# A change to a kernel

A Trainium2 kernel in raw Bass. Each change is traced through the code before it is run; then its result is given, and at the end why.

## The inputs

From the reference program:

~~~python
D_MODEL = 1024
BATCH = 1
SEQ = 128
DEPTH = 1
DEC_BATCH = 1
DEC_SEQ = 512
PAST_LEN = 128
GRID_W = 64
HR = 4
DK_R = 128
DV_R = 128
RET_CHUNK = 64
HG = 4
DK_G = 64
DV_G = 128
GATE_RANK = 16
GLA_TAU = 16.0
GLA_CHUNK = 16
MIX_W = HR * DV_R + HG * DV_G
IN_SIZES = (HR * DK_R, HR * DK_R, HR * DV_R, HR * DV_R,
            HG * DK_G, HG * DK_G, HG * DV_G, HG * DV_G,
            GATE_RANK, GATE_RANK)
IN_COLS = sum(IN_SIZES)
N_GROUPS = 4
EXPERTS_PER_GROUP = 8
N_EXPERTS = N_GROUPS * EXPERTS_PER_GROUP
TOP_K_INNER = 2
D_EXPERT = 256
ROPE_BASE = 10000.0
EPS = 1e-6
kernel_name = 'hybrid_retention_gla_hmoe_diffusion_step'
~~~

The reference program's inputs, by name, type and shape:

~~~text
x_prompt: float32 [1, 128, 1024]
x_sample: float32 [1, 512, 1024]
state_ret_fwd: float32 [1, 1, 4, 128, 128]
state_ret_bwd: float32 [1, 1, 4, 128, 128]
state_gla_fwd: float32 [1, 1, 4, 64, 128]
state_gla_bwd: float32 [1, 1, 4, 64, 128]
c: float32 [1, 1024]
c_ctx: float32 [1024]
w_ada: float32 [1, 1024, 6144]
b_ada: float32 [1, 6144]
norm1_w: float32 [1, 1024]
w_in: float32 [1, 1024, 3616]
ret_decay_fwd: float32 [1, 4]
ret_decay_bwd: float32 [1, 4]
ret_norm_w: float32 [1, 512]
gla_gate_w_fwd: float32 [1, 16, 256]
gla_gate_b_fwd: float32 [1, 256]
gla_gate_w_bwd: float32 [1, 16, 256]
gla_gate_b_bwd: float32 [1, 256]
gla_norm_w: float32 [1, 512]
w_out: float32 [1, 1024, 1024]
norm2_w: float32 [1, 1024]
router_group_w: float32 [1, 1024, 4]
router_group_b: float32 [1, 4]
router_expert_w: float32 [1, 1024, 32]
router_expert_b: float32 [1, 32]
expert_w_gate: float32 [1, 32, 1024, 256]
expert_w_up: float32 [1, 32, 1024, 256]
expert_w_down: float32 [1, 32, 256, 1024]
final_norm_w: float32 [1024]
~~~

## The kernel

This version passes the check below. Parts that the changes do not touch are left out, as marked.

~~~python
from contextlib import ExitStack
import concourse.bass as bass
from concourse import mybir
P = 128
D = 1024
KC = D // P
N_LAT = 512
N_CTX = 128
T = N_LAT + N_CTX
TILES = T // P
CTX = TILES - 1
LT = N_LAT // P
HEADS = 4
GLA_DK = 64
GRID_W = 64
RANK = 16
NE = 32
NG = 4
EPG = NE // NG
DE = 256
FC = DE // P
SLOTS = 64
MAX_OVER = 19
BLOCKS = NE + MAX_OVER
EPS = 1e-6
ITEM = 256
UNIT = KC * ITEM
RING = 4
STRIP = N_LAT + N_LAT - P
LEVELS = [64, 32, 16, 8, 4, 2, 1]
LEV_TILES = [(0, 2), (2, 4), (4, 5)]
IN_COLS = 3616
POOL_TILES = 1
IN_ITEMS = [("gq", 2048, 256), ("gk", 2304, 256), ("glr", 3584, 32),
# ... lines 35 to 37 left out
CARRY_AFTER = 12
LEVEL_AFTER = 4
C_IDENT, C_ROT, C_COS, C_SIN, C_MASK = 0, 128, 256, 768, 1280
C_ONES = C_MASK + 7 * P
C_TRI = C_ONES + P
C_IOTA = C_TRI + P
C_TOK = C_IOTA + 64 + 9
C_POS = C_TOK + TILES
C_ONE = C_POS + 2
C_END = C_ONE + 1
R_RELF, R_RELB, R_TF, R_TB = 0, STRIP, 2 * STRIP, 2 * STRIP + N_LAT
R_END = 2 * STRIP + 2 * N_LAT
# ... lines 50 to 52 left out
ALU = mybir.AluOpType
ACT = mybir.ActivationFunctionType
AX = mybir.AxisListType.X
class Steps:
    def __init__(self, sem, order):
        self.sem, self.order, self.n = sem, list(order), 0
    def done(self, ins, key):
        assert self.order[self.n] == key, (self.order[self.n], key)
        self.n += 1
        ins.then_inc(self.sem, 1)
    def wait(self, eng, key):
        eng.wait_ge(self.sem, self.order.index(key) + 1)
def rots_after(i, c):
    seq = [(i, c) for i in range(3, 7) for c in range(2)] + [(7, 0)]
    return seq[seq.index((i, c)) - 1] if (i, c) in seq[1:] else None
def rest_after(i):
    return [0, 1] if i == 0 else [i + 1]
def sums_after(i):
    return {0: [], 2: [], 3: rest_after(1), 4: rest_after(2) + rest_after(3)}.get(i, rest_after(i - 1))
def plan_loads():
    loads = [("ada", m, i) for m in range(2) for i in range(4)]
    for i in range(len(IN_ITEMS)):
        loads += [("in", i)] + [("rest", r) for r in rest_after(i)]
    return loads + [("out", n) for n in range(D // ITEM)]
# ... lines 77 to 79 left out
    for i, (name, _, w) in enumerate(IN_ITEMS):
# ... lines 81 to 105 left out
def plan_outputs():
    order = [("o", "g", "ctx"), ("rs", "ctx"), ("rkT",), ("o", "g", 0), ("rs", 0, 0), ("rs", 0, 1), ("T", "g", "ctx"),
             ("o", "g", 1), ("rs", 0, 2), ("rs", 0, 3), ("T", "g", 0), ("modT",),
             ("o", "g", 2), ("rst", 0), ("rst", 1), ("T", "g", 1),
             ("o", "g", 3), ("T", "g", 2), ("o", "r", "ctx")] + [("rs", 1, s) for s in range(LT)]
    order += [("T", "g", 3), ("o", "r", 0)]
    for h in range(1, HEADS):
        order += [("rs", h + 1, s) for s in range(LT) if h + 1 < HEADS] + [("T", "r", "ctx" if h == 1 else h - 2), ("o", "r", h)]
    order += [("T", "r", 2), ("T", "r", 3)]
    return [(job, job[1:] if job[0] in "oT" else None) for job in order]
BLOCKS_OUT = [block for job, block in plan_outputs() if job[0] == "o"]
def build(nc, inp, outs):
# ... lines 118 to 121 left out
    JOBS, LOADS = plan_banks(), plan_loads()
# ... lines 123 to 125 left out
    with ExitStack() as ctx:
        def sb(name, shape, dt=F32):
            return ctx.enter_context(nc.sbuf_tensor(name, shape, dt))
        def sem(name):
            return ctx.enter_context(nc.semaphore(name))
        mod_dram = nc.dram_tensor("mod_rows", (2, 6 * D), F32).ap()
        hn_dram = nc.dram_tensor("hn_rows", (T, D), F32).ap()
        ys_dram = nc.dram_tensor("expert_rows", (BLOCKS * SLOTS, D), F32).ap()
        W = sb("weights", [P, 6 * UNIT])
        X = sb("x_rows", [P, TILES, D])
        H = sb("h_cols", [P, KC * T])
        Q = sb("qkv_gates", [P, 3 * KC * T])
        G = sb("attention", [P, 5 * 4 * T])
        ident = sb("ident", [P, P])
        r_used = [0]
        def rs(*shape):
            n = 1
            for v in shape:
                n *= v
            ap = G[:, 5 * D + r_used[0]:5 * D + r_used[0] + n]
            r_used[0] += n
            return ap if len(shape) == 1 else ap.rearrange("p (a b) -> p a b", a=shape[0]) if len(shape) == 2 else \
                ap.rearrange("p (a b c) -> p a b c", a=shape[0], b=shape[1])
# ... lines 149 to 155 left out
        S = sb("small", [P, 1000])
        at = [0]
        def small(*shape):
            n = 1
            for v in shape:
                n *= v
            ap = S[:, at[0]:at[0] + n]
            at[0] += n
            if len(shape) == 2:
                ap = ap.rearrange("p (a b) -> p a b", a=shape[0])
            if len(shape) == 3:
                ap = ap.rearrange("p (a b c) -> p a b c", a=shape[0], b=shape[1])
            return ap
# ... lines 169 to 221 left out
        exb = [Q[:, 0:3 * UNIT], Q[:, 3 * UNIT:6 * UNIT], W[:, 0:3 * UNIT], W[:, 3 * UNIT:6 * UNIT]]
        exd = [v[:, 2 * UNIT:3 * UNIT].rearrange("p (j n) -> p j n", j=FC) for v in exb]
        xg = [H[0:SLOTS, n * D:(n + 1) * D] for n in range(4)]
        xte = [H[:, 4 * D + n * 512:4 * D + (n + 1) * 512].rearrange("p (k s) -> p k s", k=KC) for n in range(2)]
        exgu = [v[:, 0:2 * UNIT].rearrange("p (a k f) -> p a k f", a=2, k=KC) for v in exb]
        yb = [G[:, 3 * D + n * 512:3 * D + (n + 1) * 512] for n in range(2)]
        sil = [G[:, D + n * P:D + (n + 1) * P] for n in range(2)]
        hid = [G[:, D + (2 + n) * P:D + (3 + n) * P] for n in range(2)]
        hidT = [G[:, D + (4 + n) * P:D + (5 + n) * P].rearrange("p (j s) -> p j s", j=FC) for n in range(2)]
        yp = [[Q[:, (2 * t + k) * D:(2 * t + k + 1) * D] for k in range(2)] for t in range(TILES)]
        yo = [W[:, t * D:(t + 1) * D] for t in range(TILES)]
# ... lines 233 to 252 left out
        bank = [ctx.enter_context(nc.psum_tensor(f"bank{n}", [P, 512], F32)) for n in range(8)]
        mod_ps = bank[7]
        filled = [sem(f"bank{n}_filled") for n in range(NB1)]
        drained = [sem(f"bank{n}_drained") for n in range(NB1)]
        def where(job):
            n = job_at[job]
            return n % NB1, n // NB1
        def bk(job):
            return bank[where(job)[0]]
        def is_filled(eng, job):
            b, turn = where(job)
            eng.wait_ge(filled[b], turn + 1)
        def is_drained(eng, job):
            b, turn = where(job)
            eng.wait_ge(drained[b], turn + 1)
        def drains(ins, job):
            ins.then_inc(drained[where(job)[0]], 1)
# ... lines 270 to 283 left out
        NL = len(LEVELS)
# ... lines 285 to 366 left out
        def load_ready(eng, n):
            eng.wait_ge(landed[n % RING], 16 * (n // RING + 1))
# ... lines 369 to 372 left out
        sil_ready, hid_ready, y_filled = sem("silu_ready"), sem("hidden_ready"), sem("expert_done")
        hid_turned, hidT_ready, y_ready = sem("hidden_turned"), sem("hidden_turned_ready"), sem("expert_rows_ready")
        ys_written = [sem(f"expert_rows_written{n}") for n in range(2)]
        ov_gu_landed, ov_dn_landed = sem("overflow_gate_up_landed"), sem("overflow_down_landed")
# ... lines 377 to 391 left out
            def load_gate_up(e, b, s):
                sp.dma_start(exb[b][:, 0:UNIT], ewg_v[bass.ds(e * P, P), :]).then_inc(s, 16)
                sp.dma_start(exb[b][:, UNIT:2 * UNIT], ewu_v[bass.ds(e * P, P), :]).then_inc(s, 16)
            def load_down(e, b, s):
                sp.dma_start(exd[b], ewd_v[bass.ds(e, 1)].rearrange("e (j p) n -> p (e j) n", p=P)).then_inc(s, 16)
# ... lines 397 to 399 left out
            def mod_rows(m, dst):
                for cond in range(2):
                    sp.dma_start(dst[cond], mod_dram[cond:cond + 1, m * D:(m + 1) * D].partition_broadcast(P)).then_inc(s_bc, 16)
# ... lines 403 to 456 left out
        def _(pool):
            chain = [0]
            def link(ins):
                chain[0] += 1
                ins.then_inc(pool_chain, 1)
                pool.wait_ge(pool_chain, chain[0])
# ... lines 463 to 484 left out
            def root(ap, key, rkey):
                dve.wait(pool, key)
                pool_done(nc.gpsimd.tensor_tensor(ap, ap, power[:, 0:ap.shape[1]], ALU.pow), rkey)
# ... lines 488 to 491 left out
            def level_exponents(n):
# ... lines 493 to 496 left out
                shape = [P, 2, nb, h]
                ref = [v[0][:, :, :, 0, h - 1:h].to_broadcast(shape), v[1][:, :, :, 1, 0:1].to_broadcast(shape)]
                if n == 0:
                    dve.wait(pool, "cum")
# ... lines 501 to 507 left out
            for i, (name, _, w) in enumerate(IN_ITEMS):
# ... lines 509 to 514 left out
                if i == 7:
                    for half in range(2):
                        pool.dma_start(ys_dram[NE * SLOTS:, half * 512:(half + 1) * 512].rearrange("(b s) d -> s b d", s=SLOTS),
                                       zero.unsqueeze(1).to_broadcast([SLOTS, MAX_OVER, 512])).then_inc(s_zero, 16)
                if 7 <= i < 7 + HEADS:
                    h = i - 7
# ... lines 521 to 529 left out
                if i == CARRY_AFTER:
                    tb = [tot[:, 2 * d:2 * d + 2, :].unsqueeze(3).to_broadcast([P, 2, TILES, P]) for d in range(2)]
                    tv = [cum[:, d].rearrange("p g (t n) -> p g t n", n=P) for d in range(2)]
                    ov = [lx[:, a].rearrange("p g (t n) -> p g t n", n=P) for a in range(2)]
# ... lines 534 to 543 left out
            def scaled_queries(h):
                act.wait(pool, ("qtab", h))
                if h >= 1:
                    is_filled(pool, ("o", "r", h - 1))
                link(nc.gpsimd.tensor_tensor(qd[0], rqk[:, 0, h, 0:N_LAT], qtab[0], ALU.mult))
                pool_done(nc.gpsimd.tensor_tensor(qd[1], rqk[:, 0, h, 0:N_LAT], qtab[1], ALU.mult), ("qd", h))
# ... lines 550 to 556 left out
            def gather_block(col, b):
                nc.gpsimd.tensor_copy(idxc[b][:, :], idx[:, col]).then_inc(idxc_set, 1)
            def gather_rows(b, count):
                pool.wait_ge(idxc_set, count)
                pool.sem_inc(gathers_begun, 1)
                pool.indirect_dma_start(xg[b], None, hn_dram[:, :], bass.IndirectOffsetOnAxis(ap=idxc[b][:, :].bitcast(U32), axis=0)
                                        ).then_inc(xg_landed[b], 16)
# ... lines 564 to 602 left out
        def _(sc):
            chain = [0]
            def link(ins):
                chain[0] += 1
                ins.then_inc(act_chain, 1)
                sc.wait_ge(act_chain, chain[0])
            f = nc.scalar.activation
            for cond, v in enumerate((c_in[0], c_ctx)):
                sc.dma_start(cT[:, cond, :], v.rearrange("(p k) -> p k", k=KC)).then_inc(s_cond, 16)
            sc.dma_start(ident[:, :], consts[:, C_IDENT:C_IDENT + P]).then_inc(s_ident, 16)
            xs = x_sample.rearrange("a t d -> (a t) d")
            for t in range(TILES):
# ... lines 615 to 638 left out
            def query_tables(h):
                if h == 0:
                    dve.wait(sc, "qkB")
                else:
                    pool_s.wait(sc, ("qd", h - 1))
                link(f(qtab[0], tft[0], ACT.Exp, scale=lg[:, 0, h:h + 1]))
                act.done(f(qtab[1], tft[1], ACT.Exp, scale=lg[:, 1, h:h + 1]), ("qtab", h))
# ... lines 646 to 764 left out
            def turned_tokens(e, n, free):
                sc.wait_ge(xg_turned, e + 1)
                if free is not None:
                    sc.wait_ge(gu_filled, free)
                f(xte[n], bank[n][:, :].rearrange("p (k s) -> p k s", k=KC), ACT.Copy).then_inc(xte_ready, 1)
            def silu(e, n, free):
                sc.wait_ge(gu_filled, e + 1)
                if free is not None:
                    sc.wait_ge(hid_ready, free)
                f(sil[n], bank[2 + n][:, 0:P], ACT.Silu).then_inc(sil_ready, 1)
            def store_rows(e, n, row):
                sc.wait_ge(y_ready, e + 1)
                for half in range(2):
                    sc.dma_start(ys_dram[bass.ds(row, SLOTS), half * 512:(half + 1) * 512],
                                 yb[n][half * SLOTS:(half + 1) * SLOTS, :]).then_inc(ys_written[n], 16)
            def experts(it, first=False, last=False):
                for b in range(4):
                    e = 4 * it + b
                    if not (last and b == 3):
                        silu(e + 1, (b + 1) % 2, None if first and b == 0 else e)
                        turned_tokens(e + 2, b % 2, e + 1)
                    store_rows(e, b % 2, e * SLOTS)
# ... lines 787 to 791 left out
            turned_tokens(1, 1, None)
            experts(0, first=True)
            with sc.Fori(1, NE // 4 - 1) as it:
                experts(it)
            experts(NE // 4 - 1, last=True)
            dve.wait(sc, "dest")
            n_over = sc.value_load(over[0:1, 0:1], min_val=0, max_val=MAX_OVER)
# ... lines 799 to 814 left out
        def _(dv):
            chain = [0]
            def link(ins):
                chain[0] += 1
                ins.then_inc(dve_chain, 1)
                dv.wait_ge(dve_chain, chain[0])
            v = nc.vector
            def mean_square(out, total, n):
                return v.tensor_scalar(out, total, 1.0 / n, EPS, ALU.mult, ALU.add)
# ... lines 824 to 831 left out
            drains(v.tensor_tensor(mcol.rearrange("p (m a) k -> p m a k", m=2),
                                   bk(("mT",))[:, 0:32].rearrange("p (m k a) -> p m a k", m=2, a=2),
                                   bcol.unsqueeze(2).to_broadcast([P, 2, 2, KC]), ALU.add), ("mT",))
            is_drained(dv, ("mT",))
            dve.done(v.scalar_tensor_tensor(mcol[:, 2:4], mcol[:, 2:4], 1.0, n1col.unsqueeze(1).to_broadcast([P, 2, KC]),
                                            ALU.add, ALU.mult), "mcol")
            dve.wait(dv, "mcol")
# ... lines 839 to 851 left out
            def level_scores(n):
                for m, (t0, t1) in enumerate(LEV_TILES):
                    for a in range(2):
# ... lines 855 to 861 left out
                        else:
                            mask = masks[n - 1].bitcast(U32).unsqueeze(1).unsqueeze(1).to_broadcast([P, t1 - t0, 2, P])
                            if (m, a) == (0, 0):
                                is_drained(dv, ("lev", n - 1, 2, 1))
# ... lines 866 to 960 left out
            def pieces(b):
                return bk(("o", *b))[:, :].rearrange("p (a e) -> p a e", a=4)
            def centre(b):
                job, n = ("o", *b), BLOCKS_OUT.index(b)
                is_filled(dv, job)
                if n >= 2:
                    is_filled(dv, ("T", *BLOCKS_OUT[n - 2]))
                link(v.tensor_reduce(st1, pieces(b), AX, ALU.add))
                link(v.tensor_scalar(st1, st1, 1.0 / P, None, ALU.mult))
                dve.done(v.tensor_tensor(onorm[n % 2][:, :, :], pieces(b), st1.unsqueeze(2).to_broadcast([P, 4, P]), ALU.subtract),
                         ("cen", b))
                drains(v.memset(marks[:, n:n + 1], 0.0), job)
            def squares(b):
                act.wait(dv, ("sq", b))
                if BLOCKS_OUT.index(b):
                    dve.wait(dv, ("on", BLOCKS_OUT[BLOCKS_OUT.index(b) - 1]))
                link(v.tensor_reduce(st2, sq, AX, ALU.add))
                dve.done(mean_square(st2, st2, P), ("ms", b))
            def scaled(b):
                pool_s.wait(dv, ("rs", b))
                n = BLOCKS_OUT.index(b)
                o, roots = onorm[n % 2][:, :, :], st2.unsqueeze(2).to_broadcast([P, 4, P])
                if b[0] == "g":
                    if n >= 2:
                        is_filled(dv, ("T", *BLOCKS_OUT[n - 2]))
                    dve.done(v.tensor_tensor(o, pieces(b), roots, ALU.mult), ("on", b))
                    drains(v.memset(marks[:, n:n + 1], 0.0), ("o", *b))
                else:
                    dve.done(v.tensor_tensor(o, o, roots, ALU.mult), ("on", b))
# ... lines 990 to 1003 left out
            for job, b in plan_outputs():
                if job == ("o", "g", 0):
                    dv.wait_ge(mod_summed, 16)
                    dve.done(v.tensor_copy(modc, mod_ps[:, 0:64]), "modc")
                if job == ("modT",):
                    dv.wait_ge(s_mrow, 16 * 4)
# ... lines 1010 to 1031 left out
                elif job == ("rkT",):
                    is_filled(dv, job)
                    act.wait(dv, "wcol")
                    for d in range(2):
                        link(v.tensor_tensor(kdec[:, d], bk(job)[:, :].rearrange("p (h c) -> p h c", h=HEADS),
                                             wcol[:, d].unsqueeze(2).to_broadcast([P, HEADS, P]), ALU.mult))
                    drains(v.memset(st3[:, 1:2], 0.0), job)
                    dve.done(v.memset(st3[:, 2:3], 0.0), "kdec")
# ... lines 1040 to 1071 left out
                dve.done(v.tensor_tensor(o, mt[t % 2].rearrange("p (j k) -> p k j", k=KC),
                                         b2b[cond].rearrange("p (j k) -> p k j", k=KC), ALU.add), ("hn", t))
                if t >= 1:
                    job = ("lg", t - 1)
                    is_filled(dv, job)
                    drains(v.tensor_tensor(lgt[:, t - 1, :], bk(job)[:, 0:36], rbias, ALU.add), job)
            job = ("lg", CTX)
            is_filled(dv, job)
            drains(v.tensor_tensor(lgt[:, CTX, :], bk(job)[:, 0:36], rbias, ALU.add), job)
            is_drained(dv, job)
            def bc(ap, n):
                return ap.unsqueeze(2).to_broadcast([P, ap.shape[1], n])
            def iota(n, rows=TILES):
                return kiota[:, 0:n].unsqueeze(1).to_broadcast([P, rows, n])
            def first_max(x, n):
                m, eq, i = rs(TILES), rs(TILES, n), rs(TILES)
                link(v.tensor_reduce(m, x, AX, ALU.max))
                link(v.tensor_tensor(eq, x, bc(m, n), ALU.is_equal))
                link(v.scalar_tensor_tensor(eq, eq, -100.0, iota(n), ALU.mult, ALU.add))
                link(v.tensor_reduce(i, eq, AX, ALU.min))
                link(v.tensor_scalar(i, i, 100.0, None, ALU.add))
                link(v.tensor_tensor(eq, iota(n), bc(i, n), ALU.is_equal))
                return m, i, eq
            gl = lgt[:, :, 0:NG]
            gm, gi, g_hot = first_max(gl, NG)
            gd = rdiff[:, 0:TILES * NG].rearrange("p (t g) -> p t g", t=TILES)
            link(v.tensor_tensor(gd, gl, bc(gm, NG), ALU.subtract))
            em, es = rs(TILES, NG, EPG), rs(TILES, EPG)
            for t in range(TILES):
                ins = v.tensor_tensor(em[:, t], lgt[:, t, NG:].rearrange("p (g j) -> p g j", g=NG), bc(g_hot[:, t], EPG), ALU.mult)
            link(ins)
            for t in range(TILES):
                ins = v.tensor_reduce(es[:, t], em[:, t].rearrange("p g j -> p j g"), AX, ALU.add)
            link(ins)
            m1, i1, hot1 = first_max(es, EPG)
            es2 = rs(TILES, EPG)
            link(v.scalar_tensor_tensor(es2, hot1, -3.0e38, es, ALU.mult, ALU.add))
            m2, i2, _ = first_max(es2, EPG)
            dve.done(v.tensor_tensor(rdiff[:, TILES * NG:], m2, m1, ALU.subtract), "diffs")
            pk_e, hot = rs(2 * TILES), rs(2 * TILES, NE)
            for k, i in enumerate((i1, i2)):
                link(v.scalar_tensor_tensor(pk_e[:, k * TILES:(k + 1) * TILES], gi, float(EPG), i, ALU.mult, ALU.add))
            link(v.tensor_tensor(hot, iota(NE, 2 * TILES), bc(pk_e, NE), ALU.is_equal))
            dve.done(v.tensor_tensor(oo, hot[:, 0:TILES], hot[:, TILES:], ALU.add), "OO")
            job = ("pos",)
            is_filled(dv, job)
            place = rs(2 * TILES, NE)
            drains(v.tensor_copy(place, bk(job)[:, 0:2 * TILES * NE].rearrange("p (t e) -> p t e", e=NE)), job)
            is_drained(dv, job)
            for t in range(1, TILES):
                link(v.tensor_tensor(place[:, TILES + t], place[:, TILES + t], place[:, TILES + t - 1], ALU.add))
            link(v.tensor_tensor(place[:, 1:TILES], place[:, 1:TILES], place[:, TILES:2 * TILES - 1], ALU.add))
            count = place[:, 2 * TILES - 1]
            tmp = rs(2 * TILES, NE)
            for k in range(2):
                ks = slice(k * TILES, (k + 1) * TILES)
                link(v.tensor_tensor(tmp[:, ks], hot[:, ks], place[:, 0:TILES], ALU.mult))
            pk_p, q, slot = rs(2 * TILES), rs(2 * TILES), rs(2 * TILES)
            link(v.tensor_reduce(pk_p, tmp, AX, ALU.add))
            steps9 = kiota[:, 64:73]
            cmp9, n_ov, ov_end, ov_at = rs(NE, 9), rs(NE), rs(NE), rs(NE)
            link(v.tensor_tensor(cmp9, bc(count, 9), steps9.unsqueeze(1).to_broadcast([P, NE, 9]), ALU.is_gt))
            link(v.tensor_reduce(n_ov, cmp9, AX, ALU.add))
            link(v.tensor_tensor_scan(ov_end, kones[:, 0:NE], n_ov, 0.0, ALU.mult, ALU.add))
            link(v.tensor_tensor(ov_at, ov_end, n_ov, ALU.subtract))
            c2 = rs(2 * TILES, 9)
            link(v.tensor_tensor(c2, bc(pk_p, 9), steps9.unsqueeze(1).to_broadcast([P, 2 * TILES, 9]), ALU.is_ge))
            link(v.tensor_reduce(q, c2, AX, ALU.add))
            link(v.scalar_tensor_tensor(slot, q, -float(SLOTS), pk_p, ALU.mult, ALU.add))
            link(v.tensor_tensor(tmp, hot, ov_at.unsqueeze(1).to_broadcast([P, 2 * TILES, NE]), ALU.mult))
            va, blk, row = rs(2 * TILES), rs(2 * TILES), rs(2 * TILES)
            link(v.tensor_reduce(va, tmp, AX, ALU.add))
            link(v.tensor_tensor(va, va, q, ALU.add))
            link(v.scalar_tensor_tensor(va, va, float(NE - 1), pk_e, ALU.add, ALU.subtract))
            link(v.tensor_scalar(q, q, 1.0, None, ALU.min))
            link(v.tensor_tensor(va, va, q, ALU.mult))
            link(v.tensor_tensor(blk, va, pk_e, ALU.add))
            link(v.scalar_tensor_tensor(row, blk, float(SLOTS), slot, ALU.mult, ALU.add))
            link(v.tensor_tensor(oh_slot, iota(SLOTS, 2 * TILES), bc(slot, SLOTS), ALU.is_equal))
            link(v.tensor_tensor(oh_block, iota(BLOCKS, 2 * TILES), bc(blk, BLOCKS), ALU.is_equal))
            tok = kiota[:, C_TOK - C_IOTA:C_TOK - C_IOTA + TILES]
            for k in range(2):
                ks = slice(k * TILES, (k + 1) * TILES)
                ins = v.tensor_tensor(oh_block[:, ks], oh_block[:, ks], bc(tok, BLOCKS), ALU.mult)
            dve.done(ins, "onehots")
            job = ("idx",)
            is_filled(dv, job)
            drains(v.tensor_copy(idx[:, :], bk(job)[0:SLOTS, 0:BLOCKS]), job)
            is_drained(dv, job)
            dve.done(v.memset(st3[:, 3:4], 0.0), "idx")
            link(v.tensor_copy(dest[:, :], row))
            link(v.tensor_copy(over[0:1, 0:1], ov_end[0:1, NE - 1:NE]))
            cmpo, eob = rs(MAX_OVER, NE), rs(MAX_OVER)
            link(v.tensor_tensor(cmpo[0:1], ov_end[0:1].unsqueeze(1).to_broadcast([1, MAX_OVER, NE]),
                                 kiota[0:1, 0:MAX_OVER].unsqueeze(2).to_broadcast([1, MAX_OVER, NE]), ALU.is_le))
            link(v.tensor_reduce(eob[0:1], cmpo[0:1], AX, ALU.add))
            link(v.tensor_scalar(over[0:1, 1:], eob[0:1], float(NE - 1), None, ALU.min))
            act.wait(dv, "rexp")
            gs, p2 = rs(TILES), rdiff[:, TILES * NG:]
            link(v.tensor_reduce(gs, gd, AX, ALU.add))
            den = rs(TILES)
            link(v.tensor_scalar(den, p2, 1.0, None, ALU.add))
            link(v.tensor_tensor(den, den, gs, ALU.mult))
            link(v.reciprocal(pickw[:, 0, :], den))
            link(v.tensor_tensor(pickw[:, 1, :], pickw[:, 0, :], p2, ALU.mult))
            dve.done(v.memset(st3[:, 0:1], 0.0), "dest")
            def hidden(e, n, free):
                dv.wait_ge(sil_ready, e + 1)
                if free is not None:
                    dv.wait_ge(hid_turned, free)
                v.tensor_tensor(hid[n], sil[n], bank[2 + n][:, P:2 * P], ALU.mult).then_inc(hid_ready, 1)
            def hidden_columns(e, n, free):
                dv.wait_ge(hid_turned, e + 1)
                if free is not None:
                    dv.wait_ge(y_filled, free)
                v.tensor_copy(hidT[n], bank[6 + n][:, 0:P].rearrange("p (j s) -> p j s", j=FC)).then_inc(hidT_ready, 1)
            def expert_rows(e, n, written):
                dv.wait_ge(y_filled, e + 1)
                if written is not None:
                    dv.wait_ge(ys_written[n], written)
                v.tensor_copy(yb[n], bank[4 + n][:, :]).then_inc(y_ready, 1)
            def experts(it, first=False, last=False):
                for b in range(4):
                    e = 4 * it + b
                    if not (last and b == 3):
                        hidden(e + 1, (b + 1) % 2, None if first and b == 0 else e)
                    expert_rows(e, b % 2, None if first and b < 2 else 64 * it + 32 * (b // 2))
                    if not (last and b == 3):
                        hidden_columns(e + 1, (b + 1) % 2, None if first and b == 0 else e)
            for h in range(2):
                dv.wait_ge(s_hnw[h], 16 * (3 - h))
            hidden(0, 0, None)
            hidden_columns(0, 0, None)
            experts(0, first=True)
            with dv.Fori(1, NE // 4 - 1) as it:
                experts(it)
            experts(NE // 4 - 1, last=True)
            n_over = dv.value_load(over[0:1, 0:1], min_val=0, max_val=MAX_OVER)
            with dv.If(n_over > 0):
                with dv.Fori(0, n_over) as i:
                    hidden(NE + i, 0, NE + i)
                    hidden_columns(NE + i, 0, NE + i)
                    expert_rows(NE + i, 0, 32 * (NE // 2) + 32 * i)
            dv.wait_ge(s_fin, 16 * 3)
            def mean_squares(t):
                dv.wait_ge(ss3_ready, t + 1)
                mean_square(rstd[:, t:t + 1], ss[:, t:t + 1], D).then_inc(ms3_ready, 1)
            def final_rows(t):
                dv.wait_ge(rs3_ready, t + 1)
                v.scalar_tensor_tensor(yo[t], X[:, t, :], rstd[:, t:t + 1], fnb, ALU.mult, ALU.mult).then_inc(yo_ready, 1)
            for t in range(TILES):
                y1, y2 = yp[t]
                dv.wait_ge(yp_landed[t][1], 16)
                dv.wait_ge(y1_scaled, t + 1)
                link(v.scalar_tensor_tensor(y2, y2, pickw[:, 1, t:t + 1], y1, ALU.mult, ALU.add))
                link(v.tensor_tensor(y2, y2, g2b[int(t == CTX)], ALU.mult))
                v.tensor_tensor(X[:, t, :], X[:, t, :], y2, ALU.add).then_inc(x3_ready, 1)
                if t >= 1:
                    mean_squares(t - 1)
            mean_squares(CTX)
            for t in range(POOL_TILES, TILES):
                final_rows(t)
        @block.tensor
        def _(te):
            order = [0]
            def starts(job):
                assert JOBS[order[0]] == job, (JOBS[order[0]], job)
                order[0] += 1
                b, turn = where(job)
                if turn:
                    te.wait_ge(drained[b], turn)
                return bank[b]
            def fills(ins, job):
                ins.then_inc(filled[where(job)[0]], 1)
            mm, tr = nc.tensor.matmul, nc.tensor.transpose
            def keep_warm(n):
                for _ in range(n):
                    mm(mod_ps[:, :].rearrange("p (a c) -> p a c", a=4), ident[:, :], ident[:, :].unsqueeze(1).to_broadcast([P, 4, P]),
                       start=True, stop=True)
            act.wait(te, "cS")
            mr = [starts(("mr", n)) for n in range(4)]
            for m in range(2):
                for i in range(4):
                    te.wait_ge(landed[i], 16 * m + 16)
                    w = ring[i].rearrange("p (k c) -> p k c", k=2)
                    for half in range(2):
                        for kk in range(2):
                            ins = mm(mr[2 * m + half][0:2, :], cS[:, :, 2 * i + kk], w[:, kk, half * 512:(half + 1) * 512],
                                     start=(i == kk == 0), stop=(i == 3 and kk == 1))
                        if i == 3:
                            fills(ins, ("mr", 2 * m + half))
                    if i < 3:
                        ins.then_inc(ada_used, 1)
            def turn_modulations():
                for n in range(4):
                    is_drained(te, ("mr", n))
                ps = starts(("mT",))
                for m in range(2):
                    for k in range(KC):
                        o = 2 * (m * KC + k)
                        ins = tr(ps[:, o:o + 2], first_mod_rows[:, m * D + k:(m + 1) * D:KC], ident[0:2, 0:2])
                fills(ins, ("mT",))
            def other_modulations(r):
                dve.wait(te, ("acc", r))
                if r == 0:
                    pool_s.wait(te, "rs0")
                o = mod_ps[:, 0:64].rearrange("p (a n) -> p a n", a=2)
                for a in range(2):
                    for c in range(2):
                        ins = mm(o[:, a, 2 * r + c:2 * r + c + 1], macc[r % 2][:, a, c * P:(c + 1) * P], ones_c, start=True, stop=True)
                ins.then_inc(mod_summed, 1)
            te.wait_ge(s_ident, 32)
            act.wait(te, ("xn", CTX))
            for k in range(KC):
                ps = starts(("xT", k))
                for t in range(LT):
                    ins = tr(ps[:, t * P:(t + 1) * P], xn[:, t, k * P:(k + 1) * P], ident[:, :])
                fills(ins, ("xT", k))
                if k == 1:
                    turn_modulations()
            for half in range(2):
                ps = starts(("xTc", half))
                for k in range(4 * half, 4 * half + 4):
                    ins = tr(ps[:, (k % 4) * P:(k % 4 + 1) * P], xn[:, CTX, k * P:(k + 1) * P], ident[:, :])
                fills(ins, ("xTc", half))
            def rotate(i, c):
                job = ("rot", i, c)
                is_drained(te, ("p", i, c, "lat"))
                if (i, c) == (3, 0):
                    te.wait_ge(s_tail, 32)
                ps = starts(job)
                fills(mm(ps[:, :], rot_m, raw[(2 * (i - 3) + c) % 2], start=True, stop=True), job)
            dve.wait(te, "hT")
            for k in range(1, KC, 2):
                is_drained(te, ("xT", k))
            for i, (name, _, w) in enumerate(IN_ITEMS):
# ... lines 1308 to 1310 left out
                if name in ("gv", "rv"):
                    if rots_after(i, 0) is not None:
                        rotate(*rots_after(i, 0))
                    for t in range(TILES):
                        ps = starts(("v", i, t))
                        for k in range(KC):
                            ins = mm(ps[:, 0:ITEM], hT[:, k, t * P:(t + 1) * P], wt[:, k, :], start=(k == 0), stop=(k == KC - 1))
                        fills(ins, ("v", i, t))
                else:
                    for c in range(max(1, w // P)):
                        m = min(P, w)
                        for part, lo, hi in (("lat", 0, N_LAT), ("ctx", N_LAT, T)):
                            ps = starts(("p", i, c, part))
                            for k in range(KC):
                                ins = mm(ps[0:m, 0:hi - lo], wt[:, k, c * m:(c + 1) * m], hT[:, k, lo:hi],
                                         start=(k == 0), stop=(k == KC - 1))
                            fills(ins, ("p", i, c, part))
# ... lines 1328 to 1331 left out
                if name == "glr":
# ... lines 1333 to 1335 left out
                    for d in range(2):
                        for g in range(2):
                            for part, lo, hi in (("lat", 0, N_LAT), ("ctx", N_LAT, T)):
                                job = ("z", d, g, part)
                                ps = starts(job)
                                fills(mm(ps[:, 0:hi - lo], wgate[:, d, g * P:(g + 1) * P], glrT[:, lo:hi], start=True, stop=True), job)
                n = i - LEVEL_AFTER
                if 0 <= n <= NL:
                    dve.wait(te, ("lqk", n))
                    for m, (t0, t1) in enumerate(LEV_TILES):
                        for a in range(2):
# ... lines 1347 to 1349 left out
                            for t in range(t0, t1):
                                for g in range(2):
                                    tt, o = slice(t * P, (t + 1) * P), (2 * (t - t0) + g) * P
                                    keys = (lqk if n < NL else gqk)[pp, 1, g, tt]
                                    ins = mm(ps[:, o:o + P], keys, lqk[pp, 0, g, tt], start=True, stop=True)
                            fills(ins, job)
                if i == CARRY_AFTER + 1:
                    for d in range(2):
                        dve.wait(te, ("qkF", "qkB")[d])
                        for g in range(2):
                            job = ("kT", d, g)
                            ps = starts(job)
                            for n in range(4):
                                t = CTX if n == 0 else (n - 1, LT - n)[d]
                                ins = tr(ps[:, n * P:(n + 1) * P], (lqk, lx)[d][:, 1, g, t * P:(t + 1) * P], ident[:, :])
                            fills(ins, job)
                    for n in range(4):
                        for d in range(2):
# ... lines 1368 to 1373 left out
                            for h in range(HEADS):
                                g, a = h // 2, h % 2
                                ins = mm(ps[GLA_DK * a:GLA_DK * (a + 1), g * P:(g + 1) * P],
                                         kTok[:, 4 * d + n, g, GLA_DK * a:GLA_DK * (a + 1)],
                                         vv[:, t, 512 + h * P:512 + (h + 1) * P], start=True, stop=True)
                            fills(ins, job)
            for job, b in plan_outputs():
# ... lines 1381 to 1387 left out
                        is_drained(te, ("gu", d, 3))
                if job[0] == "T":
                    dve.wait(te, ("on", b))
                if job in (("rst", 0), ("rst", 1)):
                    dve.wait(te, "kdec")
                if job == ("o", "r", "ctx"):
                    dve.wait(te, "cmask")
                    te.wait_ge(s_rs0, 32)
                if job[0:2] == ("o", "r") and b[1] != "ctx":
                    dve.wait(te, ("rm", b[1]))
                    pool_s.wait(te, ("qd", b[1]))
                ps = starts(job)
                if job[0] == "T":
                    for a in range(4):
                        ins = tr(ps[:, a * P:(a + 1) * P], onorm[BLOCKS_OUT.index(b) % 2][:, a, :], ident[:, :])
                elif job == ("modT",):
                    ins = tr(ps[0:64, 0:P], modc, ident[:, :])
                elif job == ("o", "g", "ctx"):
                    for h in range(HEADS):
                        ins = mm(ps[:, h * P:(h + 1) * P], att[:, CTX, h, :], vv[:, CTX, 512 + h * P:512 + (h + 1) * P],
                                 start=True, stop=True)
                elif job[0:2] == ("o", "g"):
                    h = b[1]
                    g, pp = h // 2, slice(GLA_DK * (h % 2), GLA_DK * (h % 2 + 1))
                    for t in range(LT):
                        o, tt = ps[:, t * P:(t + 1) * P], slice(t * P, (t + 1) * P)
                        mm(o, att[:, t, h, :], vv[:, t, 512 + h * P:512 + (h + 1) * P], start=True, stop=False)
                        mm(o, lqk[pp, 0, g, tt], gst[pp, 0, t, g, :], start=False, stop=False)
                        ins = mm(o, lx[pp, 0, g, tt], gst[pp, 1, LT - 1 - t, g, :], start=False, stop=True)
                elif job == ("rs", "ctx"):
                    for h in range(HEADS):
                        ins = mm(ps[:, h * P:(h + 1) * P], rqk[:, 1, h, N_LAT:T], rqk[:, 0, h, N_LAT:T], start=True, stop=True)
                elif job == ("rkT",):
                    for h in range(HEADS):
                        ins = tr(ps[:, h * P:(h + 1) * P], rqk[:, 1, h, N_LAT:T], ident[:, :])
                elif job[0] == "rst":
                    for h in range(HEADS):
                        ins = mm(ps[:, h * P:(h + 1) * P], kdec[:, job[1], h, :], vv[:, CTX, h * P:(h + 1) * P], start=True, stop=True)
                elif job[0] == "rs":
                    _, h, s = job
                    ins = mm(ps[:, :], rqk[:, 1, h, s * P:(s + 1) * P], rqk[:, 0, h, 0:N_LAT], start=True, stop=True)
                elif job == ("o", "r", "ctx"):
                    for h in range(HEADS):
                        ins = mm(ps[:, h * P:(h + 1) * P], cmask[:, h, :], vv[:, CTX, h * P:(h + 1) * P], start=True, stop=True)
                else:
                    h = b[1]
                    for t in range(LT):
                        o, tt = ps[:, t * P:(t + 1) * P], slice(t * P, (t + 1) * P)
                        for s in range(LT):
                            mm(o, rmask[h][:, s, tt], vv[:, s, h * P:(h + 1) * P], start=(s == 0), stop=False)
                        for d in range(2):
                            ins = mm(o, qd[d][:, tt], rstate[:, d, h, :], start=False, stop=(d == 1))
                fills(ins, job)
            def router(t):
                dve.wait(te, ("hn", t))
                for half in range(2):
                    ps = starts(("hT", t, half))
                    for k in range(4 * half, 4 * half + 4):
                        ins = tr(ps[:, (k % 4) * P:(k % 4 + 1) * P], hn[t % 2][:, k * P:(k + 1) * P], ident[:, :])
                    fills(ins, ("hT", t, half))
                te.wait_ge(s_rt, 16 * 5)
                ps = starts(("lg", t))
                for half in range(2):
                    is_drained(te, ("hT", t, half))
                for k in range(KC):
                    ins = mm(ps[:, 0:36], hnT[:, k, :], rtw[:, k, :], start=(k == 0), stop=(k == KC - 1))
                fills(ins, ("lg", t))
            is_drained(te, ("T", "r", HEADS - 1))
            for t in range(TILES):
                for n in range(4):
                    ld = LOADS.index(("out", n))
                    load_ready(te, ld)
                    wt = ring[ld % RING].rearrange("p (k c) -> p k c", k=KC)
                    ps = starts(("mix", t, n))
                    for k in range(KC):
                        ins = mm(ps[:, 0:ITEM], hT[:, k, t * P:(t + 1) * P], wt[:, k, :], start=(k == 0), stop=(k == KC - 1))
                    fills(ins, ("mix", t, n))
                if t >= 1:
                    router(t - 1)
            keep_warm(3)
            router(CTX)
            keep_warm(8)
            dve.wait(te, "OO")
            ps = starts(("pos",))
            both = oo.rearrange("p t e -> p (t e)")
            mm(ps[:, 0:TILES * NE], ktri, both, start=True, stop=True)
            ins = mm(ps[:, TILES * NE:2 * TILES * NE], kones, both, start=True, stop=True)
            fills(ins, ("pos",))
            keep_warm(11)
            dve.wait(te, "onehots")
            ps = starts(("idx",))
            for n in range(2 * TILES):
                ins = mm(ps[0:SLOTS, 0:BLOCKS], oh_slot[:, n, :], oh_block[:, n, :], start=(n == 0), stop=(n == 2 * TILES - 1))
            fills(ins, ("idx",))
            assert order[0] == len(JOBS)
            for j in JOBS[-NB1:]:
                is_drained(te, j)
            keep_warm(4)
            def turn_tokens(e, n, b, gathered, free):
                te.wait_ge(xg_landed[b], gathered)
                if free is not None:
                    te.wait_ge(xte_ready, free)
                te.sem_inc(turns_begun, 1)
                for k in range(KC):
                    ins = tr(bank[n][:, k * SLOTS:(k + 1) * SLOTS], xg[b][:, k * P:(k + 1) * P], ident[0:SLOTS, 0:SLOTS])
                ins.then_inc(xg_turned, 1)
            def gate_up(e, n, b, free):
                te.wait_ge(xte_ready, e + 1)
                if free is not None:
                    te.wait_ge(hid_ready, free)
                for k in range(KC):
                    for j in range(FC):
                        ins = mm(bank[2 + n][j * SLOTS:(j + 1) * SLOTS, 0:2 * P], xte[n][:, k, :],
                                 exgu[b][:, :, k, j * P:(j + 1) * P], start=(k == 0), stop=(k == KC - 1))
                ins.then_inc(gu_filled, 1)
            def turn_hidden(e, n, free):
                te.wait_ge(hid_ready, e + 1)
                if free is not None:
                    te.wait_ge(hidT_ready, free)
                tr(bank[6 + n][:, 0:P], hid[n], ident[:, :]).then_inc(hid_turned, 1)
            def down(e, n, b, free):
                te.wait_ge(hidT_ready, e + 1)
                if free is not None:
                    te.wait_ge(y_ready, free)
                for j in range(FC):
                    for half in range(2):
                        ins = mm(bank[4 + n][half * SLOTS:(half + 1) * SLOTS, :], hidT[n][:, j, :],
                                 exd[b][:, j, half * 512:(half + 1) * 512], start=(j == 0), stop=(j == FC - 1))
                ins.then_inc(y_filled, 1)
            def experts(it, first=False, last=False):
                for b in range(4):
                    e = 4 * it + b
                    if not (last and b == 3):
                        te.wait_ge(gu_landed[(b + 1) % 4], 32 * it + (32 if b < 3 else 64))
                        gate_up(e + 1, (b + 1) % 2, (b + 1) % 4, None if first and b == 0 else e)
                        turn_tokens(e + 2, b % 2, (b + 2) % 4, 16 * it + (16 if b < 2 else 32), e + 1)
                    te.wait_ge(dn_landed[b], 16 * it + 16)
                    down(e, b % 2, b, None if first and b < 2 else e - 1)
                    if not (last and b == 3):
                        turn_hidden(e + 1, (b + 1) % 2, None if first and b == 0 else e)
            turn_tokens(0, 0, 0, 16, None)
            te.wait_ge(gu_landed[0], 32)
            gate_up(0, 0, 0, None)
            turn_tokens(1, 1, 1, 16, None)
            turn_hidden(0, 0, None)
            experts(0, first=True)
            with te.Fori(1, NE // 4 - 1) as it:
                experts(it)
            experts(NE // 4 - 1, last=True)
            dve.wait(te, "dest")
            n_over = te.value_load(over[0:1, 0:1], min_val=0, max_val=MAX_OVER)
            with te.If(n_over > 0):
                with te.Fori(0, n_over) as i:
                    turn_tokens(NE + 1 + i, 0, 0, 16 * (NE // 4 + 2) + 16 * i, NE + 1 + i)
                    te.wait_ge(ov_gu_landed, 32 * i + 32)
                    te.wait_ge(xte_ready, NE + 2 + i)
                    for k in range(KC):
                        for j in range(FC):
                            ins = mm(bank[2][j * SLOTS:(j + 1) * SLOTS, 0:2 * P], xte[0][:, k, :],
                                     exgu[0][:, :, k, j * P:(j + 1) * P], start=(k == 0), stop=(k == KC - 1))
                    ins.then_inc(gu_filled, 1)
                    turn_hidden(NE + i, 0, NE + i)
                    te.wait_ge(ov_dn_landed, 16 * i + 16)
                    down(NE + i, 0, 0, NE + i)
def host_constants():
    import numpy as np
    f = np.float32
    c = np.zeros((P, C_END), f)
    c[:, C_IDENT:C_IDENT + P] = np.eye(P)
    half, quarter = P // 2, P // 4
    rot = np.zeros((P, P), f)
    for base in (0, half):
        for i in range(quarter):
            rot[base + quarter + i, base + i] = -1.0
            rot[base + i, base + quarter + i] = 1.0
    c[:, C_ROT:C_ROT + P] = rot
    freqs = f(10000.0) ** (-np.arange(quarter, dtype=f) / f(quarter))
    t = np.arange(N_LAT)
    pos = np.stack([(t // GRID_W).astype(f), (t % GRID_W).astype(f)])
    for p in range(P):
        ang = (pos[p // half] * freqs[p % quarter]).astype(f)
        c[p, C_COS:C_COS + N_LAT] = np.cos(ang)
        c[p, C_SIN:C_SIN + N_LAT] = np.sin(ang)
    i, j = np.arange(P)[:, None], np.arange(P)[None, :]
    for n, h in enumerate(LEVELS[1:]):
        c[:, C_MASK + n * P:C_MASK + (n + 1) * P] = (i // (2 * h) == j // (2 * h)) & (i // h != j // h)
    c[:, C_MASK + 6 * P:C_MASK + 7 * P] = np.eye(P)
    c[:, C_ONES:C_ONES + P] = 1.0
    c[:, C_TRI:C_TRI + P] = i < j
    c[:, C_IOTA:C_IOTA + 64] = np.arange(64)
    c[:, C_IOTA + 64:C_IOTA + 73] = SLOTS * np.arange(1, 10)
    c[:, C_TOK:C_TOK + TILES] = np.arange(P)[:, None] + P * np.arange(TILES)
    c[:, C_POS] = np.arange(P)
    c[:, C_POS + 1] = P - 1 - np.arange(P)
    c[:, C_ONE] = (np.arange(P) % 32) // 8 == 2
    rc = np.zeros((P, R_END), f)
    rel = (np.arange(STRIP)[None, :] - np.arange(P)[:, None] - (N_LAT - P)).astype(f)
    rc[:, R_RELF:R_RELF + STRIP] = np.maximum(rel, 0)
    rc[:, R_RELB:R_RELB + STRIP] = np.maximum(-rel, 0)
    rc[:, R_TF:R_TF + N_LAT] = t + 1
    rc[:, R_TB:R_TB + N_LAT] = N_LAT - t
    return c, rc
_INS = ["x_prompt", "x_sample", "state_ret_fwd", "state_ret_bwd", "state_gla_fwd", "state_gla_bwd", "c", "c_ctx",
        "w_ada", "b_ada", "norm1_w", "w_in", "ret_decay_fwd", "ret_decay_bwd", "ret_norm_w", "gla_gate_w_fwd",
        "gla_gate_b_fwd", "gla_gate_w_bwd", "gla_gate_b_bwd", "gla_norm_w", "w_out", "norm2_w", "router_group_w",
        "router_group_b", "router_expert_w", "router_expert_b", "expert_w_gate", "expert_w_up", "expert_w_down",
        "final_norm_w"]
_OUTS = [(1, N_CTX, D), (1, N_LAT, D), (1, 1, HEADS, P, P), (1, 1, HEADS, P, P), (1, 1, HEADS, GLA_DK, P),
         (1, 1, HEADS, GLA_DK, P)]
def kernel(**inputs):
    import numpy as np
    import concourse.bacc as bacc
    from concourse.bass_utils import run_bass_kernel_spmd
    nc = bacc.Bacc("TRN2", target_bir_lowering=False, num_devices=1)
    arrays, ins = {}, []
    given = [(name, np.ascontiguousarray(inputs[name])) for name in _INS]
    for name, a in given + list(zip(("consts", "rconsts"), host_constants())):
        arrays[f"in_{name}"] = a
        ins.append(nc.dram_tensor(f"in_{name}", a.shape, mybir.dt.from_np(a.dtype), kind="ExternalInput").ap())
    outs = [nc.dram_tensor(f"out_{i}", shape, F32, kind="ExternalOutput").ap() for i, shape in enumerate(_OUTS)]
    build(nc, ins, outs)
    r = run_bass_kernel_spmd(nc, [arrays], core_ids=[0])
    return tuple(r.results[0][f"out_{i}"] for i in range(len(_OUTS)))
~~~

## The check

Each version is built for the chip and then run in the instruction-level simulator with its race detector on. The run must end, and the outputs must be finite and agree with the reference within bounds. A version can fail by a data race, a semaphore race, a deadlock, NaN or inf, wrong values, a read of memory that it has not written, or a refusal by the build. The simulator fills memory that was never written with NaN and refuses most reads of bytes that still belong to an earlier tile.

## Change 1, to the kernel above

~~~diff
--- before.py
+++ after.py
@@ -1184,7 +1184,7 @@
                 dv.wait_ge(hid_turned, e + 1)
                 if free is not None:
                     dv.wait_ge(y_filled, free)
-                v.tensor_copy(hidT[n], bank[6 + n][:, 0:P].rearrange("p (j s) -> p j s", j=FC)).then_inc(hidT_ready, 1)
+                v.tensor_copy(hidT[n], bank[6][:, 0:P].rearrange("p (j s) -> p j s", j=FC)).then_inc(hidT_ready, 1)
             def expert_rows(e, n, written):
                 dv.wait_ge(y_filled, e + 1)
                 if written is not None:
@@ -1500,11 +1500,15 @@
                         ins = mm(bank[2 + n][j * SLOTS:(j + 1) * SLOTS, 0:2 * P], xte[n][:, k, :],
                                  exgu[b][:, :, k, j * P:(j + 1) * P], start=(k == 0), stop=(k == KC - 1))
                 ins.then_inc(gu_filled, 1)
+            def fill_idle(n):
+                for _ in range(n):
+                    mm(mod_ps[:, 0:3 * P].rearrange("p (a c) -> p a c", a=3), ident[:, :],
+                       ident[:, :].unsqueeze(1).to_broadcast([P, 3, P]), start=True, stop=True)
             def turn_hidden(e, n, free):
                 te.wait_ge(hid_ready, e + 1)
                 if free is not None:
                     te.wait_ge(hidT_ready, free)
-                tr(bank[6 + n][:, 0:P], hid[n], ident[:, :]).then_inc(hid_turned, 1)
+                tr(bank[6][:, 0:P], hid[n], ident[:, :]).then_inc(hid_turned, 1)
             def down(e, n, b, free):
                 te.wait_ge(hidT_ready, e + 1)
                 if free is not None:
@@ -1525,6 +1529,7 @@
                     down(e, b % 2, b, None if first and b < 2 else e - 1)
                     if not (last and b == 3):
                         turn_hidden(e + 1, (b + 1) % 2, None if first and b == 0 else e)
+                        fill_idle(4)
             turn_tokens(0, 0, 0, 16, None)
             te.wait_ge(gu_landed[0], 32)
             gate_up(0, 0, 0, None)
~~~

### Trace

1. The hunks, in the diff's order.
   - `hidden_columns` (VectorE) now reads `bank[6][:, 0:P]` for every expert, where the source was `bank[6 + n]`. The destination `hidT[n]` still alternates.
   - A new `fill_idle(n)` (TensorE) issues n matmuls into `mod_ps[:, 0:384]`, which is bank 7, from `ident`. It has no wait and no increment.
   - `turn_hidden` (TensorE) now writes `bank[6][:, 0:P]` always, with unchanged waits.
   - `experts` calls `fill_idle(4)` after each `turn_hidden`, inside the same `if`.

2. Does `turn_hidden(e+1)` overwrite bank 6 before VectorE has copied expert e? Its free wait is `te.wait_ge(hidT_ready, free)` with free = e, which proves only copies 0..e-1. For e = 0 there is no free wait at all. Taken alone this is one copy short for a single bank.

3. The neighbours on TensorE settle it. At each b the order is `gate_up(e+1)`, `turn_tokens(e+2)`, `down(e)`, `turn_hidden(e+1)`, and `down(e)` begins with `te.wait_ge(hidT_ready, e + 1)`. `hidT_ready` is incremented by the copy itself, so the value e+1 means copies 0..e have completed.
   - e = 0: `turn_hidden(0)` writes bank 6, `hidden_columns(0)` raises `hidT_ready` to 1, `down(0)` waits for 1, and only then does `turn_hidden(1)` write.
   - it = 3, b = 3, e = 15: `down(15)` waits for 16, then `turn_hidden(16)` writes. The next trip starts with `gate_up(17)`, then `down(16)` waits for 17 before `turn_hidden(17)`.
   - it = 7, b = 2, e = 30: `down(30)` waits for 31, then `turn_hidden(31)` writes. At b = 3 `down(31)` waits for 32 and no turn follows.
   The queue wait precedes the transpose, and the Trainium skill on TensorE says matmuls keep program order, with only LDWEIGHTS pulled ahead. An early weight load does not write PSUM. No write meets the VectorE read, so there is also no bank 6 collision.

4. Can VectorE read the wrong expert from bank 6? `hidden_columns(e+1)` waits for `hid_turned` ≥ e+2, incremented by the transpose of e+1. Transpose e+2 cannot start until `down(e+1)` sees `hidT_ready` ≥ e+2, which comes from that very copy. The content is therefore expert e+1.

5. Overflow: `turn_hidden(NE + i, 0, NE + i)`. At i = 0 bank 6 last held expert 31, where it formerly held 30. The wait is `hidT_ready` ≥ 32, which includes copy 31. At i = 1 it is ≥ 33, which includes copy 32. The calls to `hidden_columns` use n = 0, hence bank 6 as before.

6. The SBUF double buffers: `hid[n]` is rewritten after `hid_turned` ≥ e, so expert e-1 has been transposed. `hidT[n]` is rewritten after `y_filled` ≥ e, so `down(e-1)` is finished. Neither depended on the PSUM bank.

7. Who else touches bank 7 while `fill_idle` runs? In the expert phase banks 0 and 1 hold tokens, 2 and 3 gate/up, 4 and 5 the expert rows, and 6 the turned hidden rows. With the first and third hunks together, no printed expert instruction on VectorE reads bank 7. The earlier reader `v.tensor_copy(modc, mod_ps[:, 0:64])` comes before "modc", which feeds the `modT` chain and then everything later; `keep_warm` already wrote all 512 columns after that. The job banks are drained at `for j in JOBS[-NB1:]`. `plan_banks` is left out, but no job runs once that loop has passed.

8. Could a left-out later stage (combine) use bank 7 as scratch? The last `fill_idle(4)` follows `turn_hidden(31)` and precedes `down(31)` on the in-order TensorE. Anything depending on expert 31's rows comes after `y_filled` = 32, hence after those fills. The exposure is no larger than that of the former expert 31 transpose in bank 7.

9. Legality of the new matmul: output [128, 3, 128] fp32 is 384 columns or 1536 bytes, within one 2 KiB bank. The stationary operand is the [128, 128] `ident`; the moving one is its broadcast to [128, 3, 128], the form `keep_warm` uses with 4. `start=True` clears written bits only in bank 7, and open accumulations live in banks 2 to 5. In any case none is open between `turn_hidden` and the following `gate_up`. `ident` was loaded behind `te.wait_ge(s_ident, 32)` and is never read unwritten. Values are 0 or 1 and nobody consumes them.

10. Progress: no wait was added or raised. `hid_ready`, `hid_turned`, `hidT_ready` and `y_filled` get the same number of increments from the same engines. The fills only delay TensorE, and the waits are on monotone counts. In the `Fori` body they carry no register or semaphore, so each trip is balanced. `mod_ps` is bound to `bank[7]` before the tensor block, and `fill_idle` is defined before `experts` calls it.

11. Weighing: the riskiest new access is the transpose of expert e+1 into the now single bank 6, whose own free wait is one short. It is closed by `te.wait_ge(hidT_ready, e + 1)` in the preceding `down(e)`. The filler matmuls own bank 7 alone. The forecast is that this version passes.

Verdict before the run: it passes the check (chance of passing: 95 in 100).

### Result

The version passed the check. It also gave the right result on a Trainium2 chip.

## Why change 1 passed

A near version failed with a data race:

~~~text
PsumBankConflict: PSUM bank conflict (core 0): DVE READ(bank7) and the earlier PE WRITE(bank7) both use PSUM bank 7, partitions 0-31, and nothing orders them: the earlier instruction is PE instruction #1441 and engine DVE is only synchronized with PE instructions through #1437.
Prior Instruction I-4583 :  PE Matmult out=[dt.float32@bank7_set+128:[[512, 128], [1, 384]]] in=[dt.float32@ident_set:[[128, 128], [0, 3], [1, 128]], dt.float32@ident_set:[[128, 128], [1, 128]]] start_tensor_calc=True stop_tensor_calc=True tile_size=(128, 128) tile_position=(0, 0) 
[cut]
~~~

From that version to this one:

~~~diff
--- before.py
+++ after.py
@@ -1185,5 +1185,5 @@
                 if free is not None:
                     dv.wait_ge(y_filled, free)
-                v.tensor_copy(hidT[n], bank[6 + n][:, 0:P].rearrange("p (j s) -> p j s", j=FC)).then_inc(hidT_ready, 1)
+                v.tensor_copy(hidT[n], bank[6][:, 0:P].rearrange("p (j s) -> p j s", j=FC)).then_inc(hidT_ready, 1)
             def expert_rows(e, n, written):
                 dv.wait_ge(y_filled, e + 1)
@@ -1503,5 +1503,5 @@
             def fill_idle(n):
                 for _ in range(n):
-                    mm(mod_ps[:, P:4 * P].rearrange("p (a c) -> p a c", a=3), ident[:, :],
+                    mm(mod_ps[:, 0:3 * P].rearrange("p (a c) -> p a c", a=3), ident[:, :],
                        ident[:, :].unsqueeze(1).to_broadcast([P, 3, P]), start=True, stop=True)
             def turn_hidden(e, n, free):
@@ -1509,5 +1509,5 @@
                 if free is not None:
                     te.wait_ge(hidT_ready, free)
-                tr(bank[6 + n][:, 0:P], hid[n], ident[:, :]).then_inc(hid_turned, 1)
+                tr(bank[6][:, 0:P], hid[n], ident[:, :]).then_inc(hid_turned, 1)
             def down(e, n, b, free):
                 te.wait_ge(hidT_ready, e + 1)
~~~

The fills write bank 7 with no wait or increment, so VectorE must not read that bank during the expert phase unless something orders the read and the fills. Here `turn_hidden` writes and `hidden_columns` reads `bank[6]` for every expert.

The near version used `bank[6 + n]`, so odd experts' hidden rows sat in bank 7. Its message fits exactly: VectorE's read of bank 7 is synchronized through PE #1437, likely the transpose that raises `hid_turned`. The earlier write is #1441, the fourth matmul after it, matching `fill_idle(4)`. That write starts at column 128 and covers 384 columns, while the copy reads columns 0 to 127. Disjoint columns do not help: the Trainium skill page on PSUM says that two engines must be kept apart by bank and 32-partition quadrant, and the message names the same bank and partitions 0-31.

Giving up the second bank raised another question, because the free wait of `turn_hidden(e + 1)`, read alone, asks only for `hidT_ready` of e, one copy short. The preceding `down(e)` on the same queue closes this with `te.wait_ge(hidT_ready, e + 1)`, which needs copy e complete. A version without that wait was not run.

The trace in hindsight. Step 3 decides the reuse of bank 6: `down(0)` needs `hidT_ready` 1, `down(15)` needs 16 and `down(31)` needs 32, as recounted. Step 7 closes the other half, since no printed expert instruction on VectorE reads bank 7, which is what the near version got wrong. Step 7 leaned on the left-out `plan_banks`, and step 8 on an unseen later stage. The pass settles both doubts for the simulator, and the correct chip run agrees.

To carry over. When unsynchronized filler matmuls are added to a PSUM bank, check that no other engine accesses that bank meanwhile, whatever the columns. If a double buffer is folded to one bank to make room, find the wait on the same queue that proves the last copy is complete.
